# A change to a kernel

A Trainium2 kernel in raw Bass. Each change is traced through the code before it is run; then its result is given, and at the end why.

## The inputs

From the reference program:

~~~python
D_MODEL = 1024
BATCH = 1
SEQ = 256
DEPTH = 2
GRID_W = 64
CTX_LEN = 256
N_MIXERS = 3
NORM_EPS = 1e-6
CHUNK = 64
GLA_HEADS = 4
GLA_KEY = D_MODEL // 2
GLA_VAL = D_MODEL
GLA_DK = GLA_KEY // GLA_HEADS
GLA_DV = GLA_VAL // GLA_HEADS
GLA_RANK = 16
GLA_GATE_NORM = 16.0
GLA_IN = 2 * GLA_KEY + 2 * GLA_VAL + 2 * GLA_RANK
RW_HEAD = 64
RW_HEADS = D_MODEL // RW_HEAD
RW_DECAY_LORA = 64
RW_A_LORA = 64
RW_G_LORA = 160
RW_GN_EPS = 64e-5
MB_INNER = 2 * D_MODEL
MB_HEADDIM = 64
MB_HEADS = MB_INNER // MB_HEADDIM
MB_GROUPS = 4
MB_HPG = MB_HEADS // MB_GROUPS
MB_STATE = 128
MB_BC = MB_GROUPS * MB_STATE
MB_CONV_W = 5
MB_CONV_CH = MB_INNER + 2 * MB_BC
MB_IN = 2 * MB_INNER + 2 * MB_BC + 2 * MB_HEADS
D_FF = 2816
N_EXPERTS = 8
TOP_K = 2
D_FF_EXPERT = 3584
N_GLA = len(range(0, DEPTH, N_MIXERS))
N_RWKV = len(range(1, DEPTH, N_MIXERS))
N_MAMBA = len(range(2, DEPTH, N_MIXERS))
N_DENSE = len(range(0, DEPTH, 2))
N_MOE = len(range(1, DEPTH, 2))
~~~

The reference program's inputs, by name, type and shape:

~~~text
x: float32 [1, 256, 1024]
c: float32 [1, 1024]
ctx: float32 [1, 256, 1024]
c_ctx: float32 [1024]
mod_w: float32 [2, 1024, 6144]
mod_b: float32 [2, 6144]
norm_g: float32 [2, 4, 1024]
gla_w_in: float32 [1, 1024, 3104]
gla_w_g2: float32 [1, 2, 16, 512]
gla_b_g: float32 [1, 2, 512]
gla_norm_g: float32 [1, 256]
gla_w_out: float32 [1, 1024, 1024]
rw_mu: float32 [1, 6, 1024]
rw_w_rkv: float32 [1, 3, 1024, 1024]
rw_w_o: float32 [1, 1024, 1024]
rw_w0: float32 [1, 2, 1024]
rw_w1: float32 [1, 2, 1024, 64]
rw_w2: float32 [1, 2, 64, 1024]
rw_a0: float32 [1, 2, 1024]
rw_a1: float32 [1, 2, 1024, 64]
rw_a2: float32 [1, 2, 64, 1024]
rw_g1: float32 [1, 1024, 160]
rw_g2: float32 [1, 160, 1024]
rw_k_k: float32 [1, 1024]
rw_k_a: float32 [1, 1024]
rw_r_k: float32 [1, 16, 64]
rw_ln_g: float32 [1, 1024]
rw_ln_b: float32 [1, 1024]
mb_w_in: float32 [0, 1024, 5184]
mb_conv_w: float32 [0, 5, 3072]
mb_conv_b: float32 [0, 3072]
mb_dt_bias: float32 [0, 2, 32]
mb_a_log: float32 [0, 2, 32]
mb_d: float32 [0, 32]
mb_norm_g: float32 [0, 2048]
mb_w_out: float32 [0, 2048, 1024]
ff_w_gu: float32 [1, 1024, 5632]
ff_w_d: float32 [1, 2816, 1024]
moe_router: float32 [1, 1024, 8]
moe_w_gu: float32 [1, 8, 1024, 7168]
moe_w_d: float32 [1, 8, 3584, 1024]
~~~

## The kernel

This version passes the check below. Parts that the changes do not touch are left out, as marked.

~~~python
import concourse.bass as bass
from concourse import mybir
from contextlib import ExitStack
import numpy as np
F32 = mybir.dt.float32
ALU = mybir.AluOpType
ACT = mybir.ActivationFunctionType
AX = mybir.AxisListType
P = 128
D = 1024
KT = D // P
SEG = 256
TOK = 2 * SEG
CH = 64
NCH = TOK // CH
EPS = 1e-6
GH, GDK, GDV, GRANK = 4, 128, 256, 16
GKEY, GVAL = GH * GDK, GH * GDV
DFF = 2816
FT = DFF // P
RING = 6
SLOT = 2048
PACKS = [[("mod_b", 96), ("c", 8), ("c_ctx", 8), ("gla_b_g", 8), ("gla_norm_g", 2)],
         [("norm_g", 64), ("rw_mu", 48), ("rw_w0", 16)],
         [("rw_a0", 16), ("rw_k_k", 8), ("rw_k_a", 8), ("rw_r_k", 8), ("rw_ln_g", 8), ("rw_ln_b", 8)]]
VEC = {}
# ... lines 27 to 31 left out
HP = D // P
SC = SEG // CH
GW = 64
GRK = 160
DECAY = float(np.exp(-0.5))
N_MASKS = 2 * (5 + 6 * 2 * 2)
NE, FE = 8, 3584
CAP = 112
PARTS = -(-SEG // CAP)
MORE_ITEMS = (PARTS - 1) * NE
GCOLS = 896
GT_N = GCOLS // P
GROUPS = FE // GCOLS
GU_UNITS, GU_RING, GU_SLOT = 2 * GROUPS * 4, 8, 2 * GCOLS
WD_UNITS, WD_RING, WD_SLOT = FE // SEG, 7, 2 * D
assert GU_UNITS % GU_RING == 0 and WD_UNITS % WD_RING == 0
def hybrid_backbone(nc, A, out):
    ctx = ExitStack()
    with ctx:
        def sb(name, cols):
            return ctx.enter_context(nc.sbuf_tensor(name, [P, cols], F32))
        def sem(name):
            return ctx.enter_context(nc.semaphore(name))
        X = sb("x_stream", KT * TOK)[:, :].rearrange("p (k t) -> p k t", k=KT)
        ARENA = 32000
# ... lines 57 to 65 left out
        masks2 = sb("masks2", 2 * P)
# ... lines 67 to 71 left out
        banks = ctx.enter_context(nc.psum_tensor("banks", [P, 8 * 512], F32))
        ps = [banks[:, 512 * i:512 * i + 512] for i in range(8)]
        def at(off, *dims):
            n = 1
            for d in dims:
                n *= d
            assert off + n <= ARENA, (off, n)
            v = arena[:, off:off + n]
            if len(dims) == 2:
                return v.rearrange("p (a b) -> p a b", a=dims[0])
            if len(dims) == 3:
                return v.rearrange("p (a b c) -> p a b c", a=dims[0], b=dims[1])
            return v
        x_tm = at(0, 4, D)
        packs = at(4096, 3, P)
        H = at(0, KT, TOK)
        Y1 = at(0, KT, TOK)
        Q = at(4096, GH, TOK)
        K = at(6144, GH, TOK)
        V = at(8192, 4, GVAL)
        O1 = at(8192, KT, TOK)
        R = at(12288, KT, TOK)
        GL = at(16384, TOK)
        LA = at(16896, GH, TOK)
        E = at(18944, GH, TOK)
        QF = at(20992, GH, TOK)
        KF = at(23040, GH, TOK)
        KDT = [at(25088 + 2048 * d, 4, GKEY) for d in range(2)]
        DEC = [at(29184 + 32 * d, GH, NCH) for d in range(2)]
        W2 = at(29248, 2, GKEY)
        ATT = at(18944, 2, TOK)
        ATB = at(19968, TOK)
        ST = at(20480, 2, GDV)
        KC = at(29248, GH, TOK)
        QD, KI = [QF, Q], [KF, K]
# ... lines 107 to 109 left out
        HID = at(4096, FT, TOK)
        SIL = at(15360, 4, TOK)
        O2 = at(17408, KT, TOK)
        KK, KEY = at(0, SC, HP, CH), at(2048, SC, HP, CH)
        AA = [at(4096 + 2048 * d, SC, HP, CH) for d in range(2)]
        SG = [at(8192 + 2048 * d, SC, HP, CH) for d in range(2)]
        VT = at(12288, SC, HP, CH)
        RR = at(14336, SC, HP, CH)
        YY = at(16384, SC, HP, CH)
        XX = at(16384, KT, SEG)
        HS = at(18432, KT, SEG)
        XJ = [at(20480 + 2048 * n, KT, SEG) for n in range(2)]
        WL, AL = at(24576, SEG), at(24832, SEG)
# ... lines 123 to 126 left out
        LM = [[at(30720 + 64 * (2 * m + q), CH) for q in range(2)] for m in range(6)]
        STRICT = [at(30720 + 64 * (12 + q), CH) for q in range(2)]
        INCL = [at(30720 + 64 * (14 + q), CH) for q in range(2)]
        EYE2 = at(30720 + 64 * 16, CH)
        HEAD_ONES = at(31808, P)
        PC = [at(31936 + 8 * d, HP) for d in range(2)]
        KAM = at(31952, HP)
        def halves(v):
            return [v[:, 512 * n:512 * n + 512].rearrange("p (a b) -> p a b", a=HP) for n in range(2)]
        twins = [arena[:, 18432 + 1024 * n:18432 + 1024 * n + 1024] for n in range(11)]
        twins += [ring[:, 1024 * n:1024 * n + 1024] for n in range(RING * SLOT // 1024)] + [sq[:, :], ntmp[:, :]]
        WORK = []
        BLOCK_DIAGONAL = ("B", "K", "T", "NT", "A_bd", "Lak", "NTl", "TT", "X")
# ... lines 140 to 158 left out
        HTM = at(4096, 2, D)
        XG = at(6144, KT, CAP)
        HX = at(7040, FE // P, CAP)
        SX = at(10176, GT_N, CAP)
        YS = at(10960, D)
        PG = at(11984, 2, CAP)
        PW = at(12208, 2, CAP)
        PWT = at(12432, SEG)
        YA = at(12688, KT, SEG)
        RT = at(14736, KT, NE)
        LOG, SEL, EXL, RK0 = (at(14800 + 16 * n, 2, NE) for n in range(4))
        CMB, RK = (at(14864 + 16 * PARTS * n, 2, PARTS * NE) for n in range(2))
        GT, EQ = at(14960, 2, NE, NE), at(15088, 2, NE, NE)
        TRI = at(15216, NE, NE)
        SLOTS = at(15280, P)
        BEFORE = at(15408, P)
        MX = at(15536, 2)
        OT = at(15600, 2, D)
        OVER, BELOW, COUNT = (masks2[:, 16 * n:16 * n + MORE_ITEMS] for n in range(3))
        EXPERT = masks2[:, 48:48 + MORE_ITEMS].bitcast(mybir.dt.int32)
        more_i = masks2[:, 64:64 + 2 * MORE_ITEMS + 1].bitcast(mybir.dt.int32)
        gu_slots = [ring_arena[:, GU_SLOT * i:GU_SLOT * i + GU_SLOT] for i in range(GU_RING)]
        wd_slots = [arena[:, 17664 + WD_SLOT * i:17664 + WD_SLOT * i + WD_SLOT] for i in range(WD_RING)]
        S = {n: sem(n) for n in (
            "x_in vec_in small_in consts zeroed "
            "ff_mm x_t x_t_out vec_t vec_out csil csil_zero mod_mm mod_copy mod_sel mod_add mod_out "
            "sq_ready sq_used std_ready nt_ready h_ready post_done "
            "pj pj_out gla_prep_v gla_prep_s kd_t kd_t_out "
# ... lines 187 to 189 left out
            "st_zero off_zero u_ready b_mm b_out mean_mm mean_sub var_sq var_mm var_std yn gate_mm o_in "
            "h_tm h_tm_out rt_in logits ex_in ex_out sel pos route pg xg xg_out sil hh pwt pwt_out yd_out sc sc_out gu_used wd_used "
            "v_chain s_chain p_chain out_t out_c stored").split()}
        def mod(layer, j, k, sg):
            c = 96 * layer + 2 * (8 * j + k) + (1 - sg)
            return mods[:, c:c + 1]
        def pre_gain(layer, sub, k, sg):
            c = (layer * 4 + 2 * sub) * 16 + 2 * k + (1 - sg)
            return gain[:, c:c + 1]
        def post_gain(layer, sub, k, sg):
            c = (layer * 4 + 2 * sub + 1) * 16 + 2 * k + (1 - sg)
            return gain[:, c:c + 1]
        def second_items(eng, item):
            eng.wait_ge(S["route"], 1)
            with eng.Fori(0, MORE_ITEMS) as x:
                over = eng.value_load(more_i[0:1, bass.ds(x, 1)], min_val=0, max_val=1)
                n = eng.value_load(more_i[0:1, bass.ds(x + MORE_ITEMS, 1)], min_val=NE, max_val=NE + MORE_ITEMS)
                with eng.If(over > 0):
                    item(x, n)
            return eng.value_load(more_i[0:1, 2 * MORE_ITEMS:2 * MORE_ITEMS + 1], min_val=NE, max_val=NE + MORE_ITEMS)
        def two_banks(b):
            return banks[:, 512 * b:512 * b + 1024].rearrange("p (a b) -> p a b", a=HP)
        def by_chunk(bank):
            return bank[:, 0:SEG].rearrange("p (c t) -> p c t", c=SC)
        def tok_cols(sg):
            return slice(SEG * sg, SEG * sg + SEG)
# ... lines 216 to 223 left out
        N_SMALL = 2
        def cols256(w, n, width=256):
            v = w.rearrange("(k p) n -> p k n", p=P)
            return [v[:, :, i * 256:i * 256 + width] for i in range(n)]
        chunks, frees, first = [], [], {}
        def stream(name, views, said, start, step):
            first[name] = len(chunks)
            for i, v in enumerate(views):
                chunks.append(v)
                frees.append((S[said], start + step * (i + 1)))
        def mod_rounds(layer, r):
            w = A["mod_w"][layer]
            return [w[k * P:(k + 1) * P, 2048 * r:2048 * r + 2048].rearrange("(o p) n -> p o n", o=1) for k in range(KT)]
# ... lines 237 to 256 left out
        PROJ_END = [49 + 50, 49 + 50 + 60]
        KEY_PJ = [p + 34 for p in PJ1]
        MIX_DONE = [PJ1[sg] + n for sg, ns in enumerate(((1, 18, 42, 50), (1, 18, 42, 50, 58, 60))) for n in ns]
# ... lines 260 to 264 left out
        PE_STEPS, DV_STEPS, AC_STEPS = [], [], []
# ... lines 266 to 276 left out
            def __init__(self, steps, sems):
                self.steps, self.sems = steps, sems
            def value(self, lat, i, name):
                n = len(self.steps[lat])
                return SC * len(self.steps[0]) * lat + i * n + self.steps[lat].index(name) + 1
            def before(self, lat, i):
                return SC * len(self.steps[0]) * lat + i * len(self.steps[lat])
        PES, DVS, ACS = Steps(PE_STEPS, pe_s), Steps(DV_STEPS, dv_s), Steps(AC_STEPS, ac_s)
        all_scanned = SC * (len(PE_STEPS[0]) + len(PE_STEPS[1]))
        def slot(cid, k):
            v = ring[:, (cid % RING) * SLOT:(cid % RING + 1) * SLOT]
            return v.rearrange("p (k n) -> p k n", k=k)
        def arrived(eng, cid):
            eng.wait_ge(w_in[cid % RING], 16 * (cid // RING + 1))
        block = ctx.enter_context(nc.Block())
        @block.sync
        def _(sp):
# ... lines 294 to 323 left out
            def expert(e, n):
# ... lines 325 to 332 left out
                for u in range(WD_UNITS):
                    src = wd[e, SEG * u:SEG * u + SEG, :].rearrange("(k p) n -> p k n", p=P)
                    sp.wait_ge(S["wd_used"], WD_UNITS * n + u + 1)
                    sp.dma_start(wd_slots[u % WD_RING].rearrange("p (k n) -> p k n", k=2), src).then_inc(wd_in[u % WD_RING], 16)
            with sp.Fori(0, NE) as e:
                expert(e, e)
            def more(x, n):
                e = sp.value_load(EXPERT[0:1, bass.ds(x, 1)], min_val=0, max_val=NE - 1)
                expert(e, n)
# ... lines 342 to 346 left out
        def _(pool):
            g = nc.gpsimd
            n = [0]
            def link(ins):
                n[0] += 1
                ins.then_inc(S["p_chain"], 1)
                pool.wait_ge(S["p_chain"], n[0])
# ... lines 354 to 377 left out
                def select(v, op, base, mult, pattern):
                    g.affine_select(out=v[rows], in_=v[rows], compare_op=op, fill=0.0, base=base,
                                    pattern=pattern, channel_multiplier=mult).then_inc(S["masks1"], 1)
                    count[0] += 1
                    pool.wait_ge(S["masks1"], count[0])
# ... lines 383 to 424 left out
            pool.dma_start(GW2B[0:GRK - P, :], A["rw_g2"][0, P:GRK, :]).then_inc(S["rw_small"], 16)
            pool.wait_ge(S["post_done"], 3 * KT)
            pool.dma_start(RT[:, :, :], A["moe_router"][0].rearrange("(k p) n -> p k n", p=P)).then_inc(S["rt_in"], 16)
            link(g.memset(TRI[:, :, :], 1.0))
            link(g.memset(BEFORE[:, :], 1.0))
            link(g.memset(YA[:, :, :], 0.0))
            link(g.memset(YS[0:CAP, :], 0.0))
            link(g.memset(PWT[0:CAP, :], 0.0))
            g.affine_select(out=TRI[:, :, :], in_=TRI[:, :, :], compare_op=ALU.is_gt, fill=0.0, base=0,
                            pattern=[[1, NE], [-1, NE]], channel_multiplier=0).then_inc(S["consts"], 1)
            g.affine_select(out=BEFORE[:, :], in_=BEFORE[:, :], compare_op=ALU.is_gt, fill=0.0, base=0,
                            pattern=[[1, P]], channel_multiplier=-1).then_inc(S["consts"], 1)
            g.iota(SLOTS[:, :], pattern=[[1, P]], base=0, channel_multiplier=0, allow_small_or_imprecise_dtypes=True).then_inc(S["consts"], 1)
            pool.wait_ge(S["o_in"], HP)
            pool.wait_ge(S["b_mm"], HP)
            g.iota(EXPERT, pattern=[[0, PARTS - 1], [1, NE]], base=0, channel_multiplier=0).then_inc(S["consts"], 1)
        @block.tensor
        def _(pe):
            T = nc.tensor
            def norm_stats(n, width):
                for k in range(KT):
                    pe.wait_ge(S["sq_ready"], KT * n + k + 1)
                    T.matmul(ps[7][:, 0:width], ones[:, :], sq[:, (k % 2) * TOK:(k % 2) * TOK + width],
                             start=(k == 0), stop=(k == KT - 1)).then_inc(S["sq_used"], 1)
# ... lines 449 to 460 left out
            def mod_step(r, k, bank):
                arrived(pe, first[f"mod{r}"] + k)
                w = slot(first[f"mod{r}"] + k, 4)
                for j in range(4):
                    ins = T.matmul(bank[32 * j:32 * j + 32, :], csil[r // 3][:, k, :], w[:, j, :],
                                   start=(k == 0), stop=(k == KT - 1))
                ins.then_inc(S["mod_mm"], 1)
            def mod_select(r, bank):
                pe.wait_ge(S["mod_copy"], r + 1)
                pick = ident[:, :].rearrange("p (j b) -> p j b", b=32)[:, :, 0:2]
                for c in range(4):
                    ins = T.matmul(bank[:, 0:32].rearrange("p (j c s) -> p j c s", j=4, c=4)[:, :, c, :],
                                   mod_rows[r][:, c * P:c * P + P], pick, start=True, stop=True)
                ins.then_inc(S["mod_sel"], 1)
# ... lines 475 to 483 left out
            def next_bank():
                n = tile[0]
                tile[0] += 1
                if n >= 6:
                    pe.wait_ge(S["pj_out"], n - 5)
                return ps[n % 6]
            def project(cid, src, width, n_chunks):
                for i in range(n_chunks):
                    arrived(pe, cid + i)
                    w = slot(cid + i, KT)
                    for j in range(2):
                        b = next_bank()
                        for k in range(KT):
                            ins = T.matmul(b[:, 0:width], w[:, k, j * P:j * P + P], src[:, k, :],
                                           start=(k == 0), stop=(k == KT - 1))
                        ins.then_inc(S["pj"], 1)
# ... lines 500 to 512 left out
            def gate_tiles(d):
                for h in range(GH):
                    T.matmul(next_bank()[:, :], W2[0:32, d, h * P:h * P + P], GL[0:32, :],
                             start=True, stop=True).then_inc(S["pj"], 1)
            def keys_by_token(d):
                pe.wait_ge(S["gla_prep_v"], 5 * d + 5)
                for t in range(4):
                    n = 4 * d + t
                    if n >= 2:
                        pe.wait_ge(S["kd_t_out"], n - 1)
                    for h in range(GH):
                        ins = T.transpose(ps[6 + n % 2][:, h * P:h * P + P], E[:, h, t * P:t * P + P], ident[:, :])
                    ins.then_inc(S["kd_t"], 1)
# ... lines 526 to 549 left out
            for h in range(GH):
# ... lines 551 to 564 left out
                for i in range(NCH):
                    for d in range(2):
                        if i < NCH - 1:
# ... lines 568 to 572 left out
                            T.matmul(ps[4 + d + 2 * (n % 2)][:, 0:GDV],
                                     KDT[d][r0:r0 + CH, c // 2, h * P:h * P + P],
                                     V[r0:r0 + CH, c // 2, h * GDV:h * GDV + GDV],
                                     start=True, stop=True).then_inc(S["sup"], 1)
                    if i >= 1:
                        for d in range(2):
# ... lines 579 to 637 left out
            def mix(sg):
                pe.wait_ge(S["mix_ready"], jn[0] + 1)
                jn[0] += 1
                return XJ[(jn[0] - 1) % 2]
            def hidden(w, cols, src):
                b = next_bank()
                for k in range(KT):
                    ins = T.matmul(b[0:cols, 0:SEG], w[:, k, :], src[:, k, :], start=(k == 0), stop=(k == KT - 1))
                ins.then_inc(S["pj"], 1)
            def segment(sg):
                norm_stats(4 + sg, SEG)
                pe.wait_ge(S["rw_small"], 16 * 7 * (sg + 1))
                for w1, w2, hid in ((LW1, LW2, WL), (LA1, LA2, AL)):
                    hidden(w1, P, mix(sg))
                    pe.wait_ge(S["pj_out"], tile[0])
                    for d in range(2):
                        for p in range(HP):
                            T.matmul(next_bank()[:, 0:SEG], w2[CH * d:CH * d + CH, p * P:p * P + P],
                                     hid[CH * d:CH * d + CH, :], start=True, stop=True).then_inc(S["pj"], 1)
                project(first[f"rw_k{sg}"], mix(sg), SEG, 4)
                for p in range(HP):
# ... lines 659 to 661 left out
                    T.matmul(ps[6 + p % 2][:, 0:SEG], HEAD_ONES[:, :], sq[:, (p % 2) * TOK:(p % 2) * TOK + SEG],
                             start=True, stop=True).then_inc(S["kn_mm"], 1)
                project(first[f"rw_v{sg}"], mix(sg), SEG, 4)
                if sg:
# ... lines 666 to 674 left out
                def heads(d, name, b, terms, need):
                    for c, n in need:
                        pe.wait_ge(c.sems[d], c.value(lat, i, n))
                    for p in range(HP):
                        for q, (lhs, rhs) in enumerate(terms):
                            for r in rows:
                                ins = T.matmul(bank[d][b][r, p * CH:p * CH + CH], lhs[r, p, :], rhs[r, p, :],
                                               start=(q == 0), stop=(q == len(terms) - 1))
                    ins.then_inc(pe_s[d], 1)
                def pairs(d, name, out, terms, need):
                    for c, n in need:
                        pe.wait_ge(c.sems[d], c.value(lat, i, n))
                    for p in range(HP):
                        for q, (lhs, rhs) in enumerate(terms):
                            if rhs is None:
                                ins = T.transpose(out[:, p, :], lhs[:, p, :], ident[:, :])
                            else:
                                ins = T.matmul(out[:, p, :], lhs[:, p, :], rhs[:, p, :],
                                               start=(q == 0), stop=(q == len(terms) - 1))
                    ins.then_inc(pe_s[d], 1)
                def bk(d, b):
                    return bank[d][b].rearrange("p (a b) -> p a b", a=HP)
                def bk2(d, b):
                    return two_banks(4 * d + b)
# ... lines 699 to 745 left out
            for p in range(HP):
                pe.wait_ge(S["u_ready"], p + 1)
                if p >= 2:
                    pe.wait_ge(S["b_out"], p - 1)
                T.matmul(by_chunk(ps[p % 2]), HEAD_ONES[:, :], U1[:, :, p, :], start=True, stop=True).then_inc(S["b_mm"], 1)
            for p in range(HP):
                if p >= 2:
                    pe.wait_ge(S["mean_sub"], p - 1)
                T.matmul(by_chunk(ps[2 + p % 2]), HEAD_ONES[:, :], YY[:, :, p, :], start=True, stop=True).then_inc(S["mean_mm"], 1)
            pe.wait_ge(S["rw_small"], 16 * 16)
            for p in range(HP):
# ... lines 757 to 759 left out
                T.matmul(ps[4 + p % 2][:, 0:SEG], HEAD_ONES[:, :], sq[:, (p % 2) * TOK:(p % 2) * TOK + SEG],
                         start=True, stop=True).then_inc(S["var_mm"], 1)
                if p >= 2:
                    pe.wait_ge(S["o_in"], p - 1)
                T.matmul(ps[6 + p % 2][:, 0:SEG], GW2A[:, p * P:p * P + P], G1[:, :], start=True, stop=False)
                T.matmul(ps[6 + p % 2][:, 0:SEG], GW2B[0:GRK - P, p * P:p * P + P], G2, start=False,
                         stop=True).then_inc(S["gate_mm"], 1)
            pe.wait_ge(S["o_in"], HP)
            for i in range(4):
# ... lines 769 to 779 left out
            norm_stats(7, SEG)
            T.transpose(ps[5][:, 0:P], ident[:, :], ident[:, :]).then_inc(S["wd_used"], WD_RING)
            pe.wait_ge(S["h_ready"], 5 * KT)
            pe.wait_ge(S["consts"], 10)
# ... lines 784 to 794 left out
            pe.wait_ge(S["sel"], 1)
            T.matmul(ps[5][:, 0:NE], BEFORE[:, :], SEL[:, 0, :], start=True, stop=True)
            T.matmul(ps[5][:, NE:2 * NE], ones[:, :], SEL[:, 0, :], start=True, stop=False)
            T.matmul(ps[5][:, NE:2 * NE], BEFORE[:, :], SEL[:, 1, :], start=False, stop=True)
            for t in range(2):
                ins = T.matmul(ps[5][:, 2 * NE:3 * NE], ones[:, :], SEL[:, t, :], start=(t == 0), stop=(t == 1))
            ins.then_inc(S["pos"], 1)
            pe.wait_ge(S["h_tm_out"], 4)
            pe.wait_ge(S["route"], 1)
            def scatter(n, q):
                if q < 2:
                    pe.wait_ge(S["yd_out"], 2 * n)
                    pe.wait_ge(S["pwt_out"], n)
                else:
                    pe.wait_ge(S["sc_out"], 4 * n + q - 1)
                for k in (2 * q, 2 * q + 1):
                    ins = T.matmul(ps[4 + q % 2][:, (k % 2) * SEG:(k % 2) * SEG + SEG], YS[0:CAP, k * P:k * P + P],
                                   PWT[0:CAP, :], start=True, stop=True)
                ins.then_inc(S["sc"], 1)
            def item(n):
                pe.wait_ge(S["pg"], 4 * n + 4)
                pe.wait_ge(S["pwt_out"], n)
                pe.wait_ge(S["sc_out"], 4 * n)
                for q in range(2):
                    for k in range(4 * q, 4 * q + 4):
                        for t in range(2):
                            ins = T.matmul(ps[4 + q][:, (k % 4) * CAP:(k % 4) * CAP + CAP], HTM[:, t, k * P:k * P + P],
                                           PG[:, t, :], start=(t == 0), stop=(t == 1))
                    ins.then_inc(S["xg"], 1)
                for g in range(GROUPS):
                    for half in range(2):
                        pe.wait_ge(S["sil" if half == 0 else "hh"], 2 * GROUPS * n + 2 * g)
                        for kp in range(4):
                            u = 8 * g + 4 * half + kp
                            pe.wait_ge(gu_in[u % GU_RING], 16 * (u // GU_RING + 1) + 16 * (GU_UNITS // GU_RING) * n)
                            if g == 0 and half == 0 and kp % 2 == 0:
                                pe.wait_ge(S["xg_out"], 2 * n + kp // 2 + 1)
                            w = gu_slots[u % GU_RING].rearrange("p (k n) -> p k n", k=2)
                            for c, kk in [(c, kk) for c in range(GT_N) for kk in range(2)]:
                                bank = ps[2 * half + c // 4]
                                for h in range(2):
                                    ins = T.matmul(bank[CH * h:CH * h + CH, (c % 4) * CAP:(c % 4) * CAP + CAP],
                                                   w[:, kk, c * P + CH * h:c * P + CH * h + CH], XG[:, 2 * kp + kk, :],
                                                   start=(kp == 0 and kk == 0 and c % 4 == 0), stop=(kp == 3 and kk == 1),
                                                   skip_group_check=True)
                            ins.then_inc(S["gu_used"], 1)
                    scatter(n, g)
                pe.wait_ge(S["sc_out"], 4 * n + 3)
                for t in range(2):
                    ins = T.transpose(ps[4][0:CAP, t * P:t * P + P], PW[:, t, :], ident[:, :])
                ins.then_inc(S["pwt"], 1)
                for u in range(WD_UNITS):
                    pe.wait_ge(wd_in[u % WD_RING], 16 * (u // WD_RING + 1) + 16 * (WD_UNITS // WD_RING) * n)
                    pe.wait_ge(S["hh"], 2 * GROUPS * n + 2 * ((2 * u + 1) // GT_N) + 2)
                    w = wd_slots[u % WD_RING].rearrange("p (k n) -> p k n", k=2)
                    for k in range(2):
                        for h in range(2):
                            ins = T.matmul(ps[6 + h][0:CAP, :], HX[:, 2 * u + k, :], w[:, k, 512 * h:512 * h + 512],
                                           start=(u == 0 and k == 0), stop=(u == WD_UNITS - 1 and k == 1))
                    ins.then_inc(S["wd_used"], 1)
            with pe.Fori(0, NE) as e:
                item(e)
            items = second_items(pe, lambda x, n: item(n))
            pe.wait_ge(S["sc_out"], 4 * items)
            for q in range(4):
                scatter(items, q)
            pe.wait_ge(S["sc_out"], 4 * items + 4)
            norm_stats(8, SEG)
            pe.wait_ge(S["post_done"], 4 * KT)
            for t in range(2):
                for q in range(2):
                    for k in range(4 * q, 4 * q + 4):
# ... lines 867 to 870 left out
        def _(act):
            C = nc.scalar
            n_link = [0]
            def link(ins):
                n_link[0] += 1
                ins.then_inc(S["s_chain"], 1)
                act.wait_ge(S["s_chain"], n_link[0])
            def norm_stats(n, src, width):
                for k in range(KT):
                    if KT * n + k >= 2:
                        act.wait_ge(S["sq_used"], KT * n + k - 1)
                    C.activation(sq[:, (k % 2) * TOK:(k % 2) * TOK + width], src[:, k, :], ACT.Square).then_inc(S["sq_ready"], 1)
                act.wait_ge(S["sq_used"], KT * n + KT)
                C.activation(std[:, 0:width], ps[7][:, 0:width], ACT.Sqrt, scale=1.0 / D, bias=EPS).then_inc(S["std_ready"], 1)
            def modulate(m, dst, layer, sub, segs):
                for k in range(KT):
                    act.wait_ge(S["nt_ready"], KT * m + k + 1)
                    for q, sg in enumerate(segs):
                        ins = C.activation(dst[:, k, q * SEG:(q + 1) * SEG],
                                           ntmp[:, (k % 2) * TOK + q * SEG:(k % 2) * TOK + (q + 1) * SEG], ACT.Identity,
                                           scale=pre_gain(layer, sub, k, sg), bias=mod(layer, 3 * sub, k, sg))
                    ins.then_inc(S["h_ready"], 1)
            for k in range(KT):
                act.wait_ge(S["x_t"], k + 1)
                C.copy(X[:, k, :], ps[k % 6][:, :]).then_inc(S["x_t_out"], 1)
            act.wait_ge(S["vec_out"], 3)
            act.wait_ge(S["csil_zero"], 1)
# ... lines 898 to 904 left out
            def empty(dst, func=ACT.Copy, rows=P, width=TOK, **kw):
                n = tile[0]
                tile[0] += 1
                act.wait_ge(S["pj"], n + 1)
                src = ps[n % 6][0:rows, 0:width]
                if len(dst.shape) == 3:
                    src = src.rearrange("p (c t) -> p c t", c=SC)
                C.activation(dst, src, func, **kw).then_inc(S["pj_out"], 1)
# ... lines 913 to 938 left out
            def empty_v(i):
                for t in range(4):
                    empty(V[:, t, i * 256:(i + 1) * 256], width=256)
            def empty_r(i):
                for k in (2 * i, 2 * i + 1):
                    empty(R[:, k, :], ACT.Silu)
            prep(0, empty_v)
            prep(1, empty_r)
            for h in range(GH):
                act.wait_ge(S["sinter"], 2 * (NCH - 1) * (h + 1))
                for vt in range(2):
                    C.copy(Y1[:, 2 * h + vt, :], ps[2 + vt][:, :]).then_inc(S["y_out"], 1)
            act.wait_ge(S["y_out"], 2 * GH)
            for h in range(GH):
# ... lines 953 to 975 left out
            for k in range(KT):
                C.copy(O2[:, k, :], ps[k][:, :]).then_inc(S["ffd_out"], 1)
            act.wait_ge(S["ffd_out"], KT)
            norm_stats(3, O2, TOK)
            def pairs(v, p):
                return v[:, :, p, :]
            def norm_root(sg, p):
                act.wait_ge(S["kn_max"], HP * sg + p + 1)
                q = slice((p % 2) * TOK, (p % 2) * TOK + SEG)
                C.activation(ntmp[:, q], ntmp[:, q], ACT.Sqrt).then_inc(S["kn_sqrt"], 1)
# ... lines 986 to 1017 left out
            def before_scan(g):
                for d in range(2):
                    w = WORK[d]
                    act.wait_ge(pre_v[d], 3 * g + 2)
                    C.activation(w["e1"], w["e1"], ACT.Exp, scale=-DECAY).then_inc(pre_s[d], 1)
                    C.activation(w["e3"], w["sum"], ACT.Exp, scale=DECAY).then_inc(pre_s[d], 1)
                    act.wait_ge(pre_s[d], 3 * g + 2)
                    C.activation(w["e2"], w["sum"], ACT.Exp, scale=-DECAY).then_inc(pre_s[d], 1)
            def scan(lat, i):
                def step(d, dst, src, func, scale, need):
                    for c, n in need:
                        act.wait_ge(c.sems[d], c.value(lat, i, n))
                    C.activation(dst, src, func, scale=scale).then_inc(ac_s[d], 1)
                def bk(d, b):
                    return ps[4 * d + b][:, :].rearrange("p (a b) -> p a b", a=HP)
# ... lines 1033 to 1092 left out
            modulate(4, H3, 1, 1, (1,))
            for n in range(4):
                act.wait_ge(S["h_tm"], n + 1)
                C.copy(HTM[:, n // 2, 512 * (n % 2):512 * (n % 2) + 512], ps[n][:, :]).then_inc(S["h_tm_out"], 1)
            act.wait_ge(S["ex_in"], 1)
            C.activation(EXL[:, :, :], EXL[:, :, :], ACT.Exp).then_inc(S["ex_out"], 1)
            def item(n):
                for q in range(2):
                    act.wait_ge(S["xg"], 2 * n + q + 1)
                    C.copy(XG[:, 4 * q:4 * q + 4, :], ps[4 + q][:, 0:4 * CAP].rearrange("p (a b) -> p a b", a=4))                        .then_inc(S["xg_out"], 1)
                for g in range(GROUPS):
                    act.wait_ge(S["gu_used"], GU_RING + GU_UNITS * n + 8 * g + 4)
                    act.wait_ge(S["hh"], 2 * GROUPS * n + 2 * g)
                    C.activation(SX[:, 0:4, :], ps[0][:, 0:4 * CAP].rearrange("p (a b) -> p a b", a=4), ACT.Silu).then_inc(S["sil"], 1)
                    C.activation(SX[:, 4:7, :], ps[1][:, 0:3 * CAP].rearrange("p (a b) -> p a b", a=3), ACT.Silu).then_inc(S["sil"], 1)
                act.wait_ge(S["pwt"], n + 1)
                C.copy(PWT[0:CAP, :], ps[4][0:CAP, 0:SEG]).then_inc(S["pwt_out"], 1)
                act.wait_ge(S["wd_used"], WD_RING + WD_UNITS * (n + 1))
                for h in range(2):
                    C.copy(YS[0:CAP, 512 * h:512 * h + 512], ps[6 + h][0:CAP, :]).then_inc(S["yd_out"], 1)
            with act.Fori(0, NE) as e:
                item(e)
            items = second_items(act, lambda x, n: item(n))
            act.wait_ge(S["sc_out"], 4 * items + 4)
            norm_stats(8, YA, SEG)
            for n in range(4):
                act.wait_ge(S["out_t"], n + 1)
                C.copy(OT[:, n // 2, 512 * (n % 2):512 * (n % 2) + 512], ps[n][:, :]).then_inc(S["out_c"], 1)
        @block.vector
        def _(dve):
            Vv = nc.vector
            n_link = [0]
            def link(ins):
                n_link[0] += 1
                ins.then_inc(S["v_chain"], 1)
                dve.wait_ge(S["v_chain"], n_link[0])
            def get_rstd(n, width, ready="std_ready"):
                dve.wait_ge(S[ready], n + 1)
                link(Vv.reciprocal(rstd[:, 0:width], std[:, 0:width]))
            def normalise(n, m, src, width):
                get_rstd(n, width)
                for k in range(KT):
                    if KT * m + k >= 2:
                        dve.wait_ge(S["h_ready"], KT * m + k - 1)
                    Vv.tensor_tensor(ntmp[:, (k % 2) * TOK:(k % 2) * TOK + width], src[:, k, :], rstd[:, 0:width],
                                     ALU.mult).then_inc(S["nt_ready"], 1)
            def post(n, src, width, layer, sub, segs):
                get_rstd(n, width)
                for k in range(KT):
                    link(Vv.tensor_tensor(src[:, k, :], src[:, k, :], rstd[:, 0:width], ALU.mult))
                    for q, sg in enumerate(segs):
                        cols = tok_cols(sg)
                        ins = Vv.scalar_tensor_tensor(X[:, k, cols], src[:, k, q * SEG:(q + 1) * SEG],
                                                      post_gain(layer, sub, k, sg), X[:, k, cols], ALU.mult, ALU.add)
                    ins.then_inc(S["post_done"], 1)
                    dve.wait_ge(S["post_done"], n_post[0] + k + 1)
                n_post[0] += KT
            n_post = [0]
            def mod_copy(r, bank):
                dve.wait_ge(S["mod_mm"], KT * (r + 1))
                Vv.tensor_copy(mod_rows[r], bank[:, :]).then_inc(S["mod_copy"], 1)
            def add_bias(r, bank):
                dve.wait_ge(S["mod_sel"], r + 1)
                b = VEC["mod_b"] + 16 * r
                Vv.tensor_tensor(mods[:, 32 * r:32 * r + 32].rearrange("p (j s) -> p j s", s=2),
                                 bank[:, 0:32].rearrange("p (j s) -> p j s", s=2),
                                 vecs[:, b:b + 16].unsqueeze(2).to_broadcast([P, 16, 2]), ALU.add).then_inc(S["mod_add"], 1)
                dve.wait_ge(S["mod_add"], r + 1)
            def pre_gains(layer, sub):
                m = mods[:, 96 * layer:96 * layer + 96].rearrange("p (j s) -> p j s", s=2)
                g = VEC["norm_g"] + 32 * layer + 16 * sub
                o = (layer * 4 + 2 * sub) * 16
                return Vv.scalar_tensor_tensor(gain[:, o:o + 16].rearrange("p (k s) -> p k s", s=2),
                                               m[:, 24 * sub + 8:24 * sub + 16, :], 1.0,
                                               vecs[:, g:g + 8].unsqueeze(2).to_broadcast([P, 8, 2]), ALU.add, ALU.mult)
            def post_gains(layer, sub):
                m = mods[:, 96 * layer:96 * layer + 96].rearrange("p (j s) -> p j s", s=2)
                g = VEC["norm_g"] + 32 * layer + 16 * sub + 8
                o = (layer * 4 + 2 * sub + 1) * 16
                return Vv.tensor_tensor(gain[:, o:o + 16].rearrange("p (k s) -> p k s", s=2),
                                        m[:, 24 * sub + 16:24 * sub + 24, :],
                                        vecs[:, g:g + 8].unsqueeze(2).to_broadcast([P, 8, 2]), ALU.mult)
# ... lines 1175 to 1184 left out
            for d in range(2):
# ... lines 1186 to 1206 left out
                for h in range(GH):
                    L = LA[:, h, :].rearrange("p (c t) -> p c t", t=CH)
# ... lines 1209 to 1213 left out
                dve.wait_ge(S["gla_prep_s"], 4 * d + 4)
                Vv.tensor_tensor(E[:, :, :], (K if d == 0 else KC)[:, :, :], E[:, :, :], ALU.mult).then_inc(S["gla_prep_v"], 1)
                if d == 1:
                    for r in (1, 2):
# ... lines 1218 to 1283 left out
            def minus(out_, a, b):
                link(Vv.tensor_tensor(out_, a, b, ALU.subtract))
            def negated(out_, a):
                link(Vv.tensor_scalar(out_, a, -1.0, None, ALU.mult))
# ... lines 1288 to 1345 left out
            def pick(v, d, g):
                return v[:, g % SC if d == 0 else SC - 1 - g % SC, :, :]
            def sums(g):
                for d in range(2):
                    w = WORK[d]
                    sg_c = pick(SG[d], d, g).rearrange("p a b -> p (a b)")
                    run = w["sum"].rearrange("p a b -> p (a b)")
                    if d == 1:
                        sg_c, run = sg_c[:, ::-1], run[:, ::-1]
                    Vv.tensor_tensor_scan(run, chunk_reset[:, :], sg_c, 0.0, ALU.mult, ALU.add).then_inc(pre_v[d], 1)
                for d in range(2):
                    w = WORK[d]
                    dve.wait_ge(pre_v[d], 3 * g + 1)
                    Vv.tensor_tensor(w["e1"], w["sum"], pick(SG[d], d, g), ALU.subtract).then_inc(pre_v[d], 1)
            def removal(g):
                for d in range(2):
                    dve.wait_ge(pre_s[d], 3 * g + 1)
                    Vv.tensor_tensor(WORK[d]["A"], pick(KK, d, g), WORK[d]["e1"], ALU.mult).then_inc(pre_v[d], 1)
            def scan(lat, i):
                w = WORK
                def bk(d, b):
                    return ps[4 * d + b][:, :].rearrange("p (a b) -> p a b", a=HP)
                def over(v):
                    return v.unsqueeze(1).to_broadcast([P, HP, CH])
                def vec(v):
                    return v.unsqueeze(2).to_broadcast([P, HP, CH])
                def need(d, *what):
                    for c, n in what:
                        dve.wait_ge(c.sems[d], c.value(lat, i, n))
                    dve.wait_ge(dv_s[d], DVS.before(lat, i) + said[d])
                def said_one(d):
                    said[d] += 1
                said = [0, 0]
                def mult(d, dst, a, b, *what):
                    need(d, *what)
                    Vv.tensor_tensor(dst, a, b, ALU.mult).then_inc(dv_s[d], 1)
                    said_one(d)
                def add(d, dst, a, b, *what):
                    need(d, *what)
                    Vv.tensor_tensor(dst, a, b, ALU.add).then_inc(dv_s[d], 1)
                    said_one(d)
                def by_blocks(d, dst, a, b):
                    for r in (slice(0, CH), slice(CH, P)):
                        mult(d, dst[r, :, r], a[r], b[r])
# ... lines 1390 to 1392 left out
                for d in range(2):
# ... lines 1394 to 1401 left out
                    need(d)
                    Vv.tensor_copy(PC[d], w[d]["e2"][:, :, CH - 1 if d == 0 else 0]).then_inc(dv_s[d], 1)
                    said_one(d)
                for d in range(2):
# ... lines 1406 to 1409 left out
                def blocks(v):
                    return v.rearrange("p a (q b) -> p (a q) b", q=2)
                def over2(v, n=2 * HP):
                    return v.unsqueeze(1).to_broadcast([P, n, v.shape[-1]])
                for d in range(2):
                    mult(d, blocks(w[d]["TT"]), blocks(w[d]["NT"]), over2(LM[0][d]), (ACS, "NT"))
                    need(d)
                    Vv.tensor_tensor(w[d]["TT"], over2(ident[:, :], HP), w[d]["TT"], ALU.subtract).then_inc(dv_s[d], 1)
                    said_one(d)
                    mult(d, blocks(w[d]["NTl"]), blocks(w[d]["NT"]), over2(LM[1][d]))
# ... lines 1420 to 1469 left out
            def bank3(b):
                return ps[b][:, 0:SEG].rearrange("p (c t) -> p c t", c=SC)
# ... lines 1472 to 1512 left out
            link(Vv.reciprocal(MX[:, :], MX[:, :]))
            for q in range(PARTS):
                link(Vv.tensor_tensor(CMB[:, :, NE * q:NE * q + NE], EXL[:, :, :], MX[:, :].unsqueeze(2).to_broadcast([P, 2, NE]), ALU.mult))
            dve.wait_ge(S["pos"], 1)
            link(Vv.scalar_tensor_tensor(RK0[:, :, :], ps[5][:, 0:2 * NE].rearrange("p (a b) -> p a b", a=2), 1.0,
                                         SEL[:, :, :], ALU.add, ALU.mult))
            for q in range(PARTS):
                link(Vv.tensor_scalar(RK[:, :, NE * q:NE * q + NE], RK0[:, :, :], -1.0 - float(CAP * q), None, ALU.add))
            for q in range(PARTS - 1):
                link(Vv.tensor_scalar(OVER[:, NE * q:NE * q + NE], ps[5][:, 2 * NE:3 * NE], CAP * (q + 1) + 0.5, None, ALU.is_gt))
            link(Vv.memset(BELOW, 1.0))
            link(Vv.tensor_tensor_scan(COUNT, BELOW, OVER, float(NE), ALU.mult, ALU.add))
            link(Vv.tensor_copy(more_i[:, 2 * MORE_ITEMS:2 * MORE_ITEMS + 1], COUNT[:, MORE_ITEMS - 1:MORE_ITEMS]))
            link(Vv.tensor_tensor(BELOW, COUNT, OVER, ALU.subtract))
            link(Vv.tensor_copy(more_i[:, 0:MORE_ITEMS], OVER))
            Vv.tensor_copy(more_i[:, MORE_ITEMS:2 * MORE_ITEMS], BELOW).then_inc(S["route"], 1)
            dve.wait_ge(S["route"], 1)
            def add_out(n, q):
                dve.wait_ge(S["sc"], 4 * n + q + 1)
                v = YA[:, 2 * q:2 * q + 2, :]
                Vv.tensor_tensor(v, v, ps[4 + q % 2][:, :].rearrange("p (a b) -> p a b", a=2), ALU.add).then_inc(S["sc_out"], 1)
            def item(x, n):
                dve.wait_ge(S["xg"], 2 * n)
                dve.wait_ge(S["pwt"], n)
                for t in range(2):
                    pos = RK[:, t, :][:, bass.ds(x, 1)]
                    wt = CMB[:, t, :][:, bass.ds(x, 1)]
                    Vv.tensor_scalar(PG[:, t, :], SLOTS[:, 0:CAP], pos, None, ALU.is_equal).then_inc(S["pg"], 1)
                    Vv.tensor_scalar(PW[:, t, :], SLOTS[:, 0:CAP], pos, wt, ALU.is_equal, ALU.mult).then_inc(S["pg"], 1)
                for g in range(GROUPS):
                    dve.wait_ge(S["sil"], 2 * GROUPS * n + 2 * g + 2)
                    dve.wait_ge(S["gu_used"], GU_RING + GU_UNITS * n + 8 * g + 8)
                    t0 = GT_N * g
                    Vv.tensor_tensor(HX[:, t0:t0 + 4, :], SX[:, 0:4, :], ps[2][:, 0:4 * CAP].rearrange("p (a b) -> p a b", a=4),
                                     ALU.mult).then_inc(S["hh"], 1)
                    Vv.tensor_tensor(HX[:, t0 + 4:t0 + 7, :], SX[:, 4:7, :], ps[3][:, 0:3 * CAP].rearrange("p (a b) -> p a b", a=3),
                                     ALU.mult).then_inc(S["hh"], 1)
                    add_out(n, g)
            with dve.Fori(0, NE) as e:
                item(e, e)
            items = second_items(dve, lambda x, n: item(x + NE, n))
            for q in range(4):
                add_out(items, q)
            post(8, YA, SEG, 1, 1, (1,))
_INS = ["x", "c", "ctx", "c_ctx", "mod_w", "mod_b", "norm_g", "gla_w_in", "gla_w_g2", "gla_b_g", "gla_norm_g",
        "gla_w_out", "rw_mu", "rw_w_rkv", "rw_w_o", "rw_w0", "rw_w1", "rw_w2", "rw_a0", "rw_a1", "rw_a2", "rw_g1",
        "rw_g2", "rw_k_k", "rw_k_a", "rw_r_k", "rw_ln_g", "rw_ln_b", "ff_w_gu", "ff_w_d", "moe_router", "moe_w_gu",
        "moe_w_d"]
def kernel(**inputs):
    import concourse.bacc as bacc
    from concourse.bass_utils import run_bass_kernel_spmd
    nc = bacc.Bacc("TRN2", target_bir_lowering=False, num_devices=1)
    arrays, aps = {}, {}
    for name in _INS:
        a = np.ascontiguousarray(inputs[name])
        arrays["in_" + name] = a
        aps[name] = nc.dram_tensor("in_" + name, a.shape, mybir.dt.from_np(a.dtype), kind="ExternalInput").ap()
    out = nc.dram_tensor("out", (1, SEG, D), F32, kind="ExternalOutput").ap()
    hybrid_backbone(nc, aps, out)
    return run_bass_kernel_spmd(nc, [arrays], core_ids=[0]).results[0]["out"]
~~~

## The check

Each version is built for the chip and then run in the instruction-level simulator with its race detector on. The run must end, and the outputs must be finite and agree with the reference within bounds. A version can fail by a data race, a semaphore race, a deadlock, NaN or inf, wrong values, a read of memory that it has not written, or a refusal by the build. The simulator fills memory that was never written with NaN and refuses most reads of bytes that still belong to an earlier tile.

## Change 1, to the kernel above

~~~diff
--- before.py
+++ after.py
@@ -38,7 +38,8 @@
 NE, FE = 8, 3584
 CAP = 112
 PARTS = -(-SEG // CAP)
-MORE_ITEMS = (PARTS - 1) * NE
+MORE_PARTS = (PARTS - 1) * NE
+MORE_ITEMS = (2 * SEG - 1) // CAP
 GCOLS = 896
 GT_N = GCOLS // P
 GROUPS = FE // GCOLS
@@ -174,9 +175,11 @@
         BEFORE = at(15408, P)
         MX = at(15536, 2)
         OT = at(15600, 2, D)
-        OVER, BELOW, COUNT = (masks2[:, 16 * n:16 * n + MORE_ITEMS] for n in range(3))
-        EXPERT = masks2[:, 48:48 + MORE_ITEMS].bitcast(mybir.dt.int32)
+        OVER, BELOW, COUNT = (masks2[:, 16 * n:16 * n + MORE_PARTS] for n in range(3))
+        EXPERT = masks2[:, 48:48 + MORE_PARTS].bitcast(mybir.dt.int32)
         more_i = masks2[:, 64:64 + 2 * MORE_ITEMS + 1].bitcast(mybir.dt.int32)
+        MORE_ON, MORE_PART = masks2[:, 96:96 + MORE_ITEMS], masks2[:, 112:112 + MORE_ITEMS]
+        PICK = masks2[:, 128:128 + MORE_ITEMS * MORE_PARTS].rearrange("p (a b) -> p a b", a=MORE_ITEMS)
         gu_slots = [ring_arena[:, GU_SLOT * i:GU_SLOT * i + GU_SLOT] for i in range(GU_RING)]
         wd_slots = [arena[:, 17664 + WD_SLOT * i:17664 + WD_SLOT * i + WD_SLOT] for i in range(WD_RING)]
         S = {n: sem(n) for n in (
@@ -203,9 +206,8 @@
             eng.wait_ge(S["route"], 1)
             with eng.Fori(0, MORE_ITEMS) as x:
                 over = eng.value_load(more_i[0:1, bass.ds(x, 1)], min_val=0, max_val=1)
-                n = eng.value_load(more_i[0:1, bass.ds(x + MORE_ITEMS, 1)], min_val=NE, max_val=NE + MORE_ITEMS)
                 with eng.If(over > 0):
-                    item(x, n)
+                    item(eng.value_load(more_i[0:1, bass.ds(x + MORE_ITEMS, 1)], min_val=0, max_val=MORE_PARTS - 1), x + NE)
             return eng.value_load(more_i[0:1, 2 * MORE_ITEMS:2 * MORE_ITEMS + 1], min_val=NE, max_val=NE + MORE_ITEMS)
         def two_banks(b):
             return banks[:, 512 * b:512 * b + 1024].rearrange("p (a b) -> p a b", a=HP)
@@ -428,7 +430,6 @@
             link(g.memset(TRI[:, :, :], 1.0))
             link(g.memset(BEFORE[:, :], 1.0))
             link(g.memset(YA[:, :, :], 0.0))
-            link(g.memset(YS[0:CAP, :], 0.0))
             link(g.memset(PWT[0:CAP, :], 0.0))
             g.affine_select(out=TRI[:, :, :], in_=TRI[:, :, :], compare_op=ALU.is_gt, fill=0.0, base=0,
                             pattern=[[1, NE], [-1, NE]], channel_multiplier=0).then_inc(S["consts"], 1)
@@ -803,18 +804,19 @@
             pe.wait_ge(S["route"], 1)
             def scatter(n, q):
                 if q < 2:
-                    pe.wait_ge(S["yd_out"], 2 * n)
+                    pe.wait_ge(S["yd_out"], 2 * n + 2)
                     pe.wait_ge(S["pwt_out"], n)
+                    pe.wait_ge(S["sc_out"], 4 * n)
                 else:
                     pe.wait_ge(S["sc_out"], 4 * n + q - 1)
                 for k in (2 * q, 2 * q + 1):
                     ins = T.matmul(ps[4 + q % 2][:, (k % 2) * SEG:(k % 2) * SEG + SEG], YS[0:CAP, k * P:k * P + P],
                                    PWT[0:CAP, :], start=True, stop=True)
                 ins.then_inc(S["sc"], 1)
-            def item(n):
+            def item(n, first):
                 pe.wait_ge(S["pg"], 4 * n + 4)
                 pe.wait_ge(S["pwt_out"], n)
-                pe.wait_ge(S["sc_out"], 4 * n)
+                pe.wait_ge(S["sc_out"], 4 * n if first else 4 * n + 4)
                 for q in range(2):
                     for k in range(4 * q, 4 * q + 4):
                         for t in range(2):
@@ -838,7 +840,8 @@
                                                    start=(kp == 0 and kk == 0 and c % 4 == 0), stop=(kp == 3 and kk == 1),
                                                    skip_group_check=True)
                             ins.then_inc(S["gu_used"], 1)
-                    scatter(n, g)
+                    if first:
+                        scatter(n, g)
                 pe.wait_ge(S["sc_out"], 4 * n + 3)
                 for t in range(2):
                     ins = T.transpose(ps[4][0:CAP, t * P:t * P + P], PW[:, t, :], ident[:, :])
@@ -853,11 +856,14 @@
                                            start=(u == 0 and k == 0), stop=(u == WD_UNITS - 1 and k == 1))
                     ins.then_inc(S["wd_used"], 1)
             with pe.Fori(0, NE) as e:
-                item(e)
-            items = second_items(pe, lambda x, n: item(n))
-            pe.wait_ge(S["sc_out"], 4 * items)
+                item(e, True)
             for q in range(4):
-                scatter(items, q)
+                scatter(NE, q)
+            def more(x, n):
+                item(n, False)
+                for q in range(4):
+                    scatter(n + 1, q)
+            items = second_items(pe, more)
             pe.wait_ge(S["sc_out"], 4 * items + 4)
             norm_stats(8, SEG)
             pe.wait_ge(S["post_done"], 4 * KT)
@@ -1096,7 +1102,12 @@
                 C.copy(HTM[:, n // 2, 512 * (n % 2):512 * (n % 2) + 512], ps[n][:, :]).then_inc(S["h_tm_out"], 1)
             act.wait_ge(S["ex_in"], 1)
             C.activation(EXL[:, :, :], EXL[:, :, :], ACT.Exp).then_inc(S["ex_out"], 1)
+            def down_out(n):
+                act.wait_ge(S["wd_used"], WD_RING + WD_UNITS * n)
+                for h in range(2):
+                    C.copy(YS[0:CAP, 512 * h:512 * h + 512], ps[6 + h][0:CAP, :]).then_inc(S["yd_out"], 1)
             def item(n):
+                down_out(n)
                 for q in range(2):
                     act.wait_ge(S["xg"], 2 * n + q + 1)
                     C.copy(XG[:, 4 * q:4 * q + 4, :], ps[4 + q][:, 0:4 * CAP].rearrange("p (a b) -> p a b", a=4))                        .then_inc(S["xg_out"], 1)
@@ -1107,12 +1118,10 @@
                     C.activation(SX[:, 4:7, :], ps[1][:, 0:3 * CAP].rearrange("p (a b) -> p a b", a=3), ACT.Silu).then_inc(S["sil"], 1)
                 act.wait_ge(S["pwt"], n + 1)
                 C.copy(PWT[0:CAP, :], ps[4][0:CAP, 0:SEG]).then_inc(S["pwt_out"], 1)
-                act.wait_ge(S["wd_used"], WD_RING + WD_UNITS * (n + 1))
-                for h in range(2):
-                    C.copy(YS[0:CAP, 512 * h:512 * h + 512], ps[6 + h][0:CAP, :]).then_inc(S["yd_out"], 1)
             with act.Fori(0, NE) as e:
                 item(e)
             items = second_items(act, lambda x, n: item(n))
+            down_out(items)
             act.wait_ge(S["sc_out"], 4 * items + 4)
             norm_stats(8, YA, SEG)
             for n in range(4):
@@ -1522,16 +1531,26 @@
                 link(Vv.tensor_scalar(OVER[:, NE * q:NE * q + NE], ps[5][:, 2 * NE:3 * NE], CAP * (q + 1) + 0.5, None, ALU.is_gt))
             link(Vv.memset(BELOW, 1.0))
             link(Vv.tensor_tensor_scan(COUNT, BELOW, OVER, float(NE), ALU.mult, ALU.add))
-            link(Vv.tensor_copy(more_i[:, 2 * MORE_ITEMS:2 * MORE_ITEMS + 1], COUNT[:, MORE_ITEMS - 1:MORE_ITEMS]))
-            link(Vv.tensor_tensor(BELOW, COUNT, OVER, ALU.subtract))
-            link(Vv.tensor_copy(more_i[:, 0:MORE_ITEMS], OVER))
-            Vv.tensor_copy(more_i[:, MORE_ITEMS:2 * MORE_ITEMS], BELOW).then_inc(S["route"], 1)
+            link(Vv.tensor_copy(more_i[:, 2 * MORE_ITEMS:2 * MORE_ITEMS + 1], COUNT[:, MORE_PARTS - 1:MORE_PARTS]))
+            def by_item(v):
+                return v.unsqueeze(1).to_broadcast([P, MORE_ITEMS, MORE_PARTS])
+            link(Vv.tensor_tensor(PICK, SLOTS[:, NE + 1:NE + 1 + MORE_ITEMS].unsqueeze(2).to_broadcast([P, MORE_ITEMS, MORE_PARTS]),
+                                  by_item(COUNT), ALU.is_equal))
+            link(Vv.tensor_tensor(PICK, PICK, by_item(OVER), ALU.mult))
+            link(Vv.reduce_sum(MORE_ON, PICK, axis=AX.X))
+            link(Vv.tensor_tensor(PICK, PICK, by_item(SLOTS[:, 0:MORE_PARTS]), ALU.mult))
+            link(Vv.reduce_sum(MORE_PART, PICK, axis=AX.X))
+            link(Vv.tensor_copy(more_i[:, 0:MORE_ITEMS], MORE_ON))
+            Vv.tensor_copy(more_i[:, MORE_ITEMS:2 * MORE_ITEMS], MORE_PART).then_inc(S["route"], 1)
             dve.wait_ge(S["route"], 1)
             def add_out(n, q):
                 dve.wait_ge(S["sc"], 4 * n + q + 1)
                 v = YA[:, 2 * q:2 * q + 2, :]
                 Vv.tensor_tensor(v, v, ps[4 + q % 2][:, :].rearrange("p (a b) -> p a b", a=2), ALU.add).then_inc(S["sc_out"], 1)
-            def item(x, n):
+            def item(x, n, first):
+                if not first:
+                    for q in range(4):
+                        add_out(n, q)
                 dve.wait_ge(S["xg"], 2 * n)
                 dve.wait_ge(S["pwt"], n)
                 for t in range(2):
@@ -1547,10 +1566,11 @@
                                      ALU.mult).then_inc(S["hh"], 1)
                     Vv.tensor_tensor(HX[:, t0 + 4:t0 + 7, :], SX[:, 4:7, :], ps[3][:, 0:3 * CAP].rearrange("p (a b) -> p a b", a=3),
                                      ALU.mult).then_inc(S["hh"], 1)
-                    add_out(n, g)
+                    if first:
+                        add_out(n, g)
             with dve.Fori(0, NE) as e:
-                item(e, e)
-            items = second_items(dve, lambda x, n: item(x + NE, n))
+                item(e, e, True)
+            items = second_items(dve, lambda x, n: item(x + NE, n, False))
             for q in range(4):
                 add_out(items, q)
             post(8, YA, SEG, 1, 1, (1,))
~~~

### Trace

1. Hunks in order.
   - Constants: `MORE_PARTS` = (3-1)*8 = 16, and `MORE_ITEMS` = 511//112 = 4.
   - `masks2` views: OVER, BELOW, COUNT and EXPERT stay 16 wide. `more_i` is 64..72, MORE_ON 96..99, MORE_PART 112..115, PICK 128..191.
   - `second_items`: 4 trips; the part is loaded inside the If, and the ordinal is `x + NE`.
   - Pool: the YS memset is removed.
   - PE: scatter waits change (`yd_out` 2n+2, `sc_out` 4n), `item` gains `first`, and scatters of extra items follow the item.
   - ACT: the copy of ps[6], ps[7] to YS moves to `down_out(n)` at the head of an item.
   - DVE: compaction of the parts list; `add_out` moves to the head of extra items.

2. Are four extra items enough? Top-2 routing of 256 tokens gives 512 assignments. An expert with j extra parts holds more than 112j tokens, so k extras in total need more than 112k. Five would need over 560. Four is the maximum, and the total read lies in 8..12, as `max_val=NE + MORE_ITEMS` says.

3. Layout of `masks2`, 256 columns. OVER 0..15, BELOW 16..31, COUNT 32..47, EXPERT 48..63, `more_i` 64..72, MORE_ON 96..99, MORE_PART 112..115, PICK 128..191. Nothing overlaps. DVE writes its views there only after it has waited `pos`, late in layer 1. The EXPERT write keeps its place and width.

4. Compaction values. COUNT is the running sum starting from 8. Suppose OVER is set at parts 2 and 5. COUNT at part 2 is 9 and stays 9 through parts 3 and 4; at part 5 it becomes 10. `SLOTS[:, NE + 1:NE + 1 + MORE_ITEMS]` holds 9, 10, 11, 12. Row 0 equals 9 at parts 2, 3, 4, and the product with OVER leaves part 2. Row 1 leaves part 5. Rows 2 and 3 become zero. MORE_ON is 1,1,0,0 and MORE_PART is 2,5,0,0. Active x values are therefore always a prefix, so `x + NE` is 8, 9, exactly the ordinals the semaphores expect.

5. Is every new operand legal and written? PICK is [P,4,16] fp32 in SBUF; `by_item(v)` broadcasts [P,16] to [P,4,16]; the SLOTS view broadcasts along the last dim. `reduce_sum` over X gives [P,4], on the free axis VectorE can reduce. Each step before the last copy is in `link`, which waits for its own completion, answering the Vector page's warning about same-engine reads after writes. SLOTS comes from the Pool iota. Its DVE reads in the old `item` had no later cross-engine wait than `pos` before trip 0 (`xg` and `pwt` thresholds are 0). The new reads also stand after `dve.wait_ge(S["pos"], 1)`, and PE signals `pos` after `consts` 10. Whether 10 counts every iota depends on left-out increments, but the protection is the one SLOTS already had.

6. Visibility of `more_i`. The total and on-flags are linked; the last copy, of MORE_PART, increments `route`, on which every reader waits. Columns 0..3, 4..7 and 8 are all written. The part index is at most 15, so EXPERT[x] stays in 16 columns, and `x + NE` reaches 23 in 24-column RK and CMB. Column 8+part is the right rank block: NE*(1+q)+e.

7. YS lost its memset; what does the first scatter read? `scatter(0, 0)` waits `yd_out` 2. ACT's `down_out(0)` waits `wd_used` 0+7, supplied by the PE transpose with `then_inc(S["wd_used"], WD_RING)`. It then copies all 512 columns of rows 0..111 of ps[6] and ps[7]. Both banks were written across their full width, for instance as the O2 banks copied by `C.copy(O2[:, k, :], ps[k][:, :])`, and later by scan and gate work. The stale contents are finite values of a passing run. PWT still has its memset zeros, so the products are 0 and YA gains 0. No unwritten memory and no NaN enters.

8. Could that first copy race? Gate matmuls and `norm_stats(7, SEG)` precede the transpose on PE, and the TensorE page says matmuls complete in program order. Left-out lines 784 to 794 hold the logits bank. ACT reaches `down_out(0)` only after `ex_in`, which DVE gives after consuming logits, so even use of bank 6 or 7 there is past. Earlier arena users of YS (10960..11983) are behind `ex_in` and `wd_used` as well.

9. First loop, trip 0 on PE. XG matmuls go to ps[4], ps[5]; kp=0 and kp=2 wait `xg_out` 1 and 2, freeing those banks. Scatter 0 and 1 use them, 2 and 3 wait `sc_out` 1 and 2. Then `sc_out` 3 precedes the PW transpose into ps[4], whose last reader was add_out q=2. Down matmuls into ps[6], ps[7] come after `yd_out` 2, so ACT's reads are finished.

10. Middle trip, n=3. ACT's `down_out(3)` waits 7+42=49, the completion of item 2's down matmuls, and makes `yd_out` 8. PE's scatter(3,0) wants 8, `pwt_out` 3 and `sc_out` 12. It combines item 2's YS with item 2's PWT. ACT replaces PWT only after `pwt` 4, issued behind all scatter(3) matmuls. ACT replaces YS in `down_out(4)` only at 63, likewise behind them. Both overwrites close on PE's completion order.

11. End of the first loop. PE runs `scatter(8, q)`, wanting `yd_out` 18, `pwt_out` 8, `sc_out` 32. With no extras, ACT loads 8 and runs `down_out(8)` at `wd_used` 119; DVE loads 8 and runs `add_out(8, q)`. The final `sc_out` wait is 36, met exactly. PE's later write of ps[7] in `norm_stats(8)` is behind scatter's `yd_out` wait.

12. One extra, n=8: is there a cycle? ACT starts with `down_out(8)`, so `yd_out` is 18; PE scatters 8; DVE's extra item starts with four `add_out(8, q)`, then `xg` 16 and `pwt` 8, then PG and PW bring `pg` to 36. PE waits `pg` 36, `sc_out` 36, then writes ps[4], ps[5], now free. Gate/up runs without scatters on PE and without adds on DVE, both keyed by `first`. The transpose gives `pwt` 9, ACT `pwt_out` 9; scatter(9) wants `yd_out` 20, `pwt_out` 9, `sc_out` 36. ACT delivers through `down_out(9)`, either at the next item's head or after the loop. DVE adds sit at the matching place. No cycle appears.

13. Maximum case: four extras make items=12. The last `down_out(12)` gives `yd_out` 26 and scatter(12) wants 26; the final `sc_out` is 52. Inactive x values change no semaphore on any of the engines.

14. Names and registers: parameter `first` shadows the chunk dictionary, but `item` never indexes that dictionary. `x + NE` is an ordinary expression like the earlier `4 * n + 4`. The weight loader's waits in `expert` are partly left out; its ordinal argument still runs 8, 9, and so on. The printed `wd_used` threshold 14n+u+1 still agrees.

15. Forecast: a pass. The riskiest new access is the copy of stale ps[6] and ps[7] into YS before any expert result. It is ordered by the transpose carrying `wd_used` 7 and neutralised by the retained `g.memset(PWT[0:CAP, :], 0.0)`. The left-out lines leave a small residue of doubt.

Verdict before the run: it passes the check (chance of passing: 88 in 100).

### Result

The version passed the check. It also gave the right result on a Trainium2 chip.

## Why change 1 passed

A near version failed with a data race:

~~~text
PsumBankConflict: PSUM bank conflict (core 0): PE WRITE(banks) and the earlier DVE READ(banks) both use PSUM bank 5, partitions 0-31, and nothing orders them: the earlier instruction is DVE instruction #1166 and engine PE is only synchronized with DVE instructions through #1165.
Prior Instruction I-15137 : DVE TensorTensor wait:S[sc]>=R[DVE_tmp_15134] out=[dt.float32@ring_arena_set+26512:[[44288, 128], [1, 512]]] in=[dt.float32@ring_arena_set+26512:[[44288, 128], [1, 512]], dt.float32@banks_set+2560:[[4096, 128], [1, 512]]] op=AluOpType.add  update:S[sc_out]++1
[cut]
~~~

From that version to this one:

~~~diff
--- before.py
+++ after.py
@@ -807,4 +807,5 @@
                     pe.wait_ge(S["yd_out"], 2 * n + 2)
                     pe.wait_ge(S["pwt_out"], n)
+                    pe.wait_ge(S["sc_out"], 4 * n)
                 else:
                     pe.wait_ge(S["sc_out"], 4 * n + q - 1)
~~~

Scatters for expert 7's result now run right after the first loop, as `scatter(NE, q)`. The last reader of `ps[5]` before them is `add_out(7, 3)`, which raises `sc_out` from 31 to 32.

PE's `item(7, True)` waits only for `sc_out` 4*7+3 = 31 before the `PW` transpose. Its down matmuls wait on `hh` up to 64, and DVE issues that increment before `add_out(7, 3)`. `yd_out` 18 comes from ACT, and `pwt_out` orders nothing about that add. The new `pe.wait_ge(S["sc_out"], 4 * n)` asks for 32 at n = 8, so `scatter(8, 1)` writes bank 5 after the read.

The near version lacks exactly that line. Its message names a PE write against a DVE add reading bank 5, which increments `sc_out`, with PE synchronized through #1165 and the add at #1166: one DVE instruction short. The likely pair is `scatter(8, 1)` and `add_out(7, 3)`; the message does not give the item number. The original was safe because `item(n)` and the post-loop code waited `4 * n` or `4 * items` first.

The rule is the PSUM page's: PE and DVE accesses to one bank and quadrant need ordering.

The trace in hindsight. The forecast was right. Step 11 touches the deciding place: it lists `sc_out` 32 for `scatter(8, q)`, but does not say that the preceding item guarantees only 31 or that `add_out(7, 3)` still reads `ps[5]`. Step 15 instead ranks the stale copy into `YS` as riskiest, a real but different hazard. Steps 5, 7, 8 and 14 lean partly on left-out lines: the `consts` count, finite old contents of banks 6 and 7, the logits bank, and the loader. The result settles those doubts for the inputs run. The branch with extra items in steps 12 and 13 is shown run only if the routing overflowed, which nothing printed tells.

To carry over. When work that reuses PSUM banks moves from the start of the next iteration to after the loop, recount which increment the last reader of each bank gives and check that the new writer waits for that full count, not only for the count one lower that sufficed inside the loop for the `PW` transpose into `ps[4]`.
